# A change to a kernel

A Trainium2 kernel in raw Bass. Each change is traced through the code before it is run; then its result is given, and at the end why.

## The inputs

From the reference program:

~~~python
D_MODEL = 1024
BATCH = 1
SEQ = 256
DEPTH = 2
GRID_W = 64
N_META = 16
HEAD_DIM = 64
N_Q_HEADS = D_MODEL // HEAD_DIM
N_KV_HEADS = 4
GROUP = N_Q_HEADS // N_KV_HEADS
QKV_WIDTH = (N_Q_HEADS + 2 * N_KV_HEADS) * HEAD_DIM
Q_BLOCK = 128
ROPE_AXIS = HEAD_DIM // 2
ROPE_THETA = 10000.0
D_RNN = D_MODEL
N_RG_BLOCKS = 4
RG_BW = D_RNN // N_RG_BLOCKS
CONV_W = 4
CONV_LEFT = 2
RG_C = 8.0
D_FF = 2816
N_ATTN = (DEPTH + 1) // 2
N_REC = DEPTH // 2
NORM_EPS = 1e-6
kernel_name = "hybrid_gqa_rglru_macaron_encoder"
_drawn_inputs = setup_inputs
def setup_inputs(seed: int = 0) -> dict:
    key = jax.random.key(seed)
    ks = jax.random.split(key, 20)
    nrm = lambda k, shape, fan_in: jax.random.normal(k, shape, jnp.float32) * (fan_in ** -0.5)
    a0 = jax.random.uniform(ks[14], (N_REC, 2, D_RNN), jnp.float32, 0.9, 0.999)
    return {
        "x": jax.random.normal(ks[0], (BATCH, SEQ, D_MODEL), jnp.float32),
        "meta_tokens": jax.random.normal(ks[1], (N_META, D_MODEL), jnp.float32),
        "norm_gains": 1.0 + 0.05 * jax.random.normal(ks[2], (DEPTH, 6, D_MODEL), jnp.float32),
        "ffn_w_in": nrm(ks[3], (DEPTH, 2, D_MODEL, 2 * D_FF), D_MODEL),
        "ffn_w_out": nrm(ks[4], (DEPTH, 2, D_FF, D_MODEL), D_FF),
        "attn_w_qkv": nrm(ks[5], (N_ATTN, D_MODEL, QKV_WIDTH), D_MODEL),
        "attn_q_gain": 1.0 + 0.05 * jax.random.normal(ks[6], (N_ATTN, HEAD_DIM), jnp.float32),
        "attn_k_gain": 1.0 + 0.05 * jax.random.normal(ks[7], (N_ATTN, HEAD_DIM), jnp.float32),
        "attn_w_o": nrm(ks[8], (N_ATTN, N_Q_HEADS * HEAD_DIM, D_MODEL), N_Q_HEADS * HEAD_DIM),
        "rec_w_in": nrm(ks[9], (N_REC, D_MODEL, 2 * D_RNN), D_MODEL),
        "rec_conv_w": nrm(ks[10], (N_REC, CONV_W, D_RNN), CONV_W),
        "rec_conv_b": 0.01 * jax.random.normal(ks[11], (N_REC, D_RNN), jnp.float32),
        "rec_gate_w": nrm(ks[12], (N_REC, 2, 2, N_RG_BLOCKS, RG_BW, RG_BW), RG_BW),
        "rec_gate_b": 0.01 * jax.random.normal(ks[13], (N_REC, 2, 2, D_RNN), jnp.float32),
        "rec_lambda": jnp.log(a0) - jnp.log1p(-a0),
        "rec_w_out": nrm(ks[15], (N_REC, D_RNN, D_MODEL), D_RNN),
    }
def setup_inputs(seed=0):
    import zlib
    import numpy as np
    out = dict(_drawn_inputs(seed))
    spreads = {}
    factors = {'rec_conv_b': 4.296, 'rec_gate_b': 34.252}
    for name, (base, spread) in spreads.items():
        noise = np.random.default_rng([zlib.crc32(name.encode()), seed]).standard_normal(out[name].shape)
        drawn = base * np.exp(spread * noise) if base else spread * noise
        out[name] = __import__('jax').numpy.asarray(drawn.astype(out[name].dtype))
    for name, factor in factors.items():
        out[name] = (out[name] * factor).astype(out[name].dtype)
    return out
~~~

## The kernel

This version passes the check below. Parts that the changes do not touch are left out, as marked.

~~~python
from contextlib import ExitStack
import numpy as np
import concourse.bass as bass
from concourse import mybir
ALU = mybir.AluOpType
ACT = mybir.ActivationFunctionType
F32 = mybir.dt.float32
F32R = mybir.dt.float32r
AX_X = mybir.AxisListType.X
P = 128
D = 1024
KC = D // P
SEQ = 256
META = 16
L = SEQ + META
# ... lines 16 to 20 left out
QT_N = D // P
# ... lines 22 to 25 left out
CONVL = 2
NB = 4
GRID_W = 64
THETA = 10000.0
EPS = 1e-6
EPS_SCALE = float(np.sqrt(D // P * EPS))
# ... lines 32 to 38 stand in the diff
FFN_IN_UNITS = FC
FFN_OUT_UNITS = 4 * len(OUT_K)
FFN_UNITS = FFN_IN_UNITS + FFN_OUT_UNITS
U_QKV = FFN_UNITS
U_WO = U_QKV + 6
U_FFN = [0, U_WO + 4, U_WO + 4 + FFN_UNITS, 0]
# ... lines 45 to 67 left out
    plan, last = [], {0: 0, 1: 0, 2: 0}
    for s in range(STEPS):
        banks = ((0, 1), (1, 2))[s % 2]
        plan.append((banks, max(last[b] for b in banks)))
# ... lines 72 to 77 left out
    tile, half = divmod(q - 1, 2)
# ... lines 79 to 88 left out
def shape_constants():
    c = np.zeros((P, C_N), np.float32)
    c[:, C_ID:C_ID + P] = np.eye(P)
    half = HD // 2
# ... lines 93 to 99 left out
    c[:, C_ONES] = 1.0 / D
    inv = (np.float32(1.0) / (np.float32(THETA) ** (np.arange(0, half, 2, dtype=np.float32) / np.float32(half)))).astype(np.float32)
    pos = np.arange(SEQ)
    zeros = np.zeros(META, np.float32)
# ... lines 104 to 111 left out
def build(nc, x, meta, gains, ffn_in, ffn_out, w_qkv, q_gain, k_gain, w_o, rec_in, conv_w, conv_b,
          gate_w, gate_b, lam, rec_out, consts, out):
    ctx = ExitStack()
    with ctx:
        def sb(name, shape, dt=F32):
            return ctx.enter_context(nc.sbuf_tensor(name, shape, dt))
        def sem(name):
            return ctx.enter_context(nc.semaphore(name))
        h = sb("h", [P, KC, L])
        with nc.sbuf_tensor("rout_x", [P, 2, KC * L], F32) as rout_x:
            pass
        xh, xl = sb("xh", [P, KC, L], F32R), sb("xl", [P, KC, L], F32R)
        raw = sb("raw", [P, WEIGHT_SLOTS, UNIT_TILES * P])
        with nc.sbuf_tensor("rout_w", [P, 2, WEIGHT_SLOTS, UNIT_TILES * P], F32) as rout_w:
            pass
        wh = sb("wh", [P, WEIGHT_SLOTS, UNIT_TILES * P], F32R)
        wl = sb("wl", [P, WEIGHT_SLOTS, UNIT_TILES * P], F32R)
# ... lines 129 to 138 left out
        hrest = sb("hrest", [P, 2 * META])
# ... lines 140 to 159 left out
        with nc.sbuf_tensor("ah", [P, FC, L], F32R) as ah, nc.sbuf_tensor("al", [P, FC, L], F32R) as al:
            pass
        with nc.sbuf_tensor("tok_in", [P, 3, D], F32) as tok_in, nc.sbuf_tensor("vrow", [96, 2, P], F32) as vrow:
            pass
        with nc.sbuf_tensor("qt", [P, QT_N, L], F32) as qt, nc.sbuf_tensor("kd", [P, NKV, L], F32) as kd, \
                nc.sbuf_tensor("vt", [KT, 3, NKV * HD], F32) as vt, nc.sbuf_tensor("pt", [KT, 2, 2, 2, 3, L], F32) as pt:
            pass
        with nc.sbuf_tensor("xc", [P, NB, 2, L], F32) as xc, nc.sbuf_tensor("gr", [P, BLOCKS_HELD, 2, 2, L], F32) as gr, \
                nc.sbuf_tensor("gi", [P, BLOCKS_HELD, 2, 2, L], F32) as gi, nc.sbuf_tensor("gw", [P, BLOCKS_HELD, 2, 2, L], F32) as gw:
            pass
        ctx.enter_context(nc.sbuf_tensor("region", [P, 2 * FC * L], F32))
        with nc.psum_tensor("score_odd", [P, 2, 512], F32) as score_odd, nc.psum_tensor("flipped", [P, 3, 512], F32) as flipped, \
                nc.psum_tensor("weighed", [P, 512], F32) as weighed, nc.psum_tensor("score_even", [P, 2, 512], F32) as score_even:
            pass
        bank = [ctx.enter_context(nc.psum_tensor(f"bank{i}", [P, 512], F32)) for i in range(8)]
        SUM_POST, SUM_PRE = bank[6], bank[7]
        SC = 384
        QSUM, ROTB, QSCALE = bank[5], bank[3], bank[6]
        U_VAL = U_QKV + 5
        def qk_bank(t):
            return {2: bank[2], 3: bank[4]}.get(t, bank[t % 2])
        def value_part(c):
            return bank[4][0:KT, 0:256] if c == 2 else bank[2][0:KT, 256 * c:256 * c + 256]
# ... lines 183 to 193 left out
        def row_start(t):
            return t % 2 * (L + META)
        def row_parts(t):
            a = row_start(t)
            if t % 2:
                return (a, slice(0, 2 * P)), (a - META, slice(2 * P, L))
            return ((a, slice(0, L)),)
        h_tok, y_tok = (v[:, :, :].rearrange("p c l -> p (c l)")[:, 0:2 * D].rearrange("p (t c) -> p t c", t=2) for v in (mg, tmp))
        last_gain = prow[:, :, :].rearrange("p c l -> p (c l)")[:, 0:D]
        junk = pad[:, :, :].rearrange("p c l -> p (c l)")[:, 0:D // 2]
        gates_used = sem("gates_used")
        s_in, s_vec = sem("gains_landed"), sem("vectors_landed")
# ... lines 206 to 212 stand in the diff
        lam_a, lam_v = sem("lambda_act"), sem("lambda_dve")
        h_ready, xh_ready, x_ready = sem("h_ready"), sem("xh_ready"), sem("x_ready")
        hsq_ready, hacc_step, pre_sum, pre_root, rc_ready, r_spread, r_ready = (sem(n) for n in (
            "hsq_ready", "hacc_step", "pre_sum", "pre_root", "rc_ready", "r_spread", "r_ready"))
        gu_done, gate_scaled, silu_done, up_scaled, a_full, ah_ready, a_ready = (sem(n) for n in (
            "gu_done", "gate_scaled", "silu_done", "up_scaled", "a_full", "ah_ready", "a_ready"))
        proj_done, sq_ready, mg_ready, acc_step, post_sum, post_root, h_scaled, hacc_set, root_inverted, h_restored = (sem(n) for n in (
            "proj_done", "sq_ready", "mg_ready", "acc_step", "post_sum", "post_root", "h_scaled", "hacc_set", "root_inverted", "h_restored"))
        qk_done, q_squared, q_gained, q_sum, q_step, q_root, q_rot, q_partner, q_cos, q_sin, q_roped, q_spread, q_final = (sem(n) for n in (
            "qk_done", "q_squared", "q_gained", "q_sum", "q_step", "q_root", "q_rot", "q_partner", "q_cos", "q_sin", "q_roped", "q_spread", "q_final"))
        v_done, rsq_ready, v_ready, k_dup = (sem(n) for n in ("v_done", "rsq_ready", "v_ready", "k_dup"))
        s_done, nmax_ready, p_exp, p_inv, p_norm, t_done, pt_ready, pv_done, oh_ready, o_ready = (sem(n) for n in (
            "s_done", "nmax_ready", "p_exp", "p_inv", "p_norm", "t_done", "pt_ready", "pv_done", "oh_ready", "o_ready"))
        xr_done, pad_zero, xr_scaled, conv_step = (sem(n) for n in ("xr_done", "pad_zero", "xr_scaled", "conv_step"))
        rout_landed = [sem(f"rout_landed{i}") for i in range(4)]
        g_done, sig_done, exp_done, tanh_done, rec_step, root_done, ix_done, b_done, scan_done, ysum_done = (sem(n) for n in (
            "g_done", "sig_done", "exp_done", "tanh_done", "rec_step", "root_done", "ix_done", "b_done", "scan_done", "ysum_done"))
        e_done, e_scaled, gelu_done, y_full = (sem(n) for n in ("e_done", "e_scaled", "gelu_done", "y_full"))
        s_out, s_gain = sem("out_stored"), sem("last_gain_landed")
        h_turned, h_turned_copied = sem("h_turned"), sem("h_turned_copied")
        last_unit_used, y_done, y_squared, y_sum, y_root, y_gained = (sem(n) for n in (
            "last_unit_used", "y_done", "y_squared", "y_sum", "y_root", "y_gained"))
        y_factor, out_ready = sem("y_factor"), [sem("out_ready0"), sem("out_ready1")]
        vec_ready = sem("vec_ready")
        norm_q_sum, norm_q_root, norm_q_ready, shift_ready, rest_doubled = (sem(n) for n in (
            "norm_q_sum", "norm_q_root", "norm_q_ready", "shift_ready", "rest_doubled"))
        s_vin, wh_half, w_half = (sem(n) for n in ("norm_gains_landed", "wh_half", "w_half"))
        landed_at, count = [], [0] * WEIGHT_SLOTS
        for u in range(UNITS):
            if U_ROUT <= u < U_FFN[3]:
                landed_at.append(None)
# ... lines 244 to 246 left out
            landed_at.append(count[u % WEIGHT_SLOTS])
        def slot(u):
            return u % WEIGHT_SLOTS
        E0_SLOT = slot(U_REC + REC_ORDER.index("e0"))
        ROUT_W = (rout_w[:, 0, E0_SLOT, :], rout_w[:, 1, E0_SLOT, :], rout_x[:, 0, 0:UNIT_TILES * P], rout_x[:, 1, 0:UNIT_TILES * P])
        ROUT_BANKS = (0, 1, 4, 5)
        def rout_dst(c):
            o = (L - META) * (c // 4)
            return bank[ROUT_BANKS[c % 4]][:, o:o + L - META]
# ... lines 256 to 261 left out
        PROJ_T0 = [META if n >= 4 else 0 for n in range(NPROJ)]
        FFN_T0 = [0, 0, 0, META]
        ACC = 9
        def last_bank(half, t):
            return bank[(4, 2)[half] + t]
# ... lines 267 to 270 left out
        REC_BANKS = {"x0": bank[0:2], "x1": bank[2:4], "x2": bank[4:6], "x3": bank[2:4],
                     "e0": bank[4:6], "e1": bank[2:4], "e2": bank[4:6], "e3": bank[2:4]}
        GATE_BANKS = (bank[6], bank[7], bank[0], bank[1])
        block = ctx.enter_context(nc.Block())
        @block.sync
        def _(sp):
            def load(u, it, kn, src):
                if u >= WEIGHT_SLOTS:
                    sp.wait_ge(w_ready, u - WEIGHT_SLOTS + 1 + WEIGHT_SLOTS * it)
                dst = raw[:, slot(u), 0:kn * 256].rearrange("p (k c) -> p k c", k=kn)
                sp.dma_start(dst, src).then_inc(landed[slot(u)], 16)
            def ffn(n):
                u0 = U_FFN[n]
                vin = ffn_in[n // 2, n % 2].rearrange("(k p) c -> p k c", p=P)
                vout = ffn_out[n // 2, n % 2].rearrange("(k p) c -> p k c", p=P)
                def pair(u, it, col):
# ... lines 287 to 295 stand in the diff
                    pair(u0, 0, 0)
                    pair(u0 + 2, 0, 256)
                if n == 0:
                    vectors()
                with sp.Fori(0, 4) as it:
                    pair(u0 + 4, it, 512 * it + 512)
# ... lines 302 to 306 left out
                with sp.Fori(0, 4) as it:
                    k0 = 0
                    for j, kn in enumerate(OUT_K):
                        load(u0 + FFN_IN_UNITS + j, it, kn, vout[:, k0:k0 + kn, bass.ds(256 * it, 256)])
                        k0 += kn
            def last_out(vout):
                sp.wait_ge(pv_done, 2 * NKV)
                sp.wait_ge(xr_done, KC)
                sp.dma_start(last_gain, gains[1, 5:6, :].broadcast_to([P, D])).then_inc(s_gain, 16)
                for half in range(2):
                    for j, kn in enumerate(LAST_K):
                        u = U_LAST + len(LAST_K) * half + j
                        sp.wait_ge(w_ready, u - WEIGHT_SLOTS + 1)
                        dst = raw[:, slot(u), 0:kn * 512].rearrange("p (k c) -> p k c", k=kn)
                        sp.dma_start(dst, vout[:, 4 * j:4 * j + kn, 512 * half:512 * half + 512]).then_inc(landed[slot(u)], 16)
            def vectors():
                sp.dma_start(vrow[V_CONVW:V_CONVB, 1, :], conv_w.rearrange("j (c p) -> (j c) p", p=P)).then_inc(s_vec, 16)
                sp.dma_start(vrow[V_CONVB:V_GATEB, 1, :], conv_b.rearrange("(c p) -> c p", p=P)).then_inc(s_vec, 16)
                sp.dma_start(vrow[V_GATEB:V_LAM, 1, :], gate_b.rearrange("d g (c p) -> (d g c) p", p=P)).then_inc(s_vec, 16)
                sp.dma_start(vrow[V_LAM:V_QG, 1, :], lam.rearrange("d (c p) -> (d c) p", p=P)).then_inc(s_vec, 16)
                for row, gain in ((V_QG, q_gain), (V_KG, k_gain)):
                    sp.dma_start(vrow[row:row + 1, 1, :].rearrange("a (n p) -> a n p", n=2),
                                 gain.rearrange("(a b p) -> a b p", a=1, b=1).broadcast_to([1, 2, HD])).then_inc(s_vec, 16)
# ... lines 330 to 339 stand in the diff
                load(U_QKV + j, 0, KC, v[:, :, c0:c0 + 256])
            v = w_o.rearrange("(k p) c -> p k c", p=P)
            for j in range(4):
                load(U_WO + j, 0, KC, v[:, :, 256 * j:256 * j + 256])
            ffn(1)
            ffn(2)
            v = rec_in.rearrange("(k p) c -> p k c", p=P)
            for j, what in enumerate(REC_ORDER):
                n, u = int(what[1]), U_REC + j
                if j >= WEIGHT_SLOTS and REC_ORDER[j - WEIGHT_SLOTS][0] == "g":
                    sp.wait_ge(g_done, 8 * int(REC_ORDER[j - WEIGHT_SLOTS][1]) + 8)
                else:
                    sp.wait_ge(w_ready, u - WEIGHT_SLOTS + 1)
                if what[0] == "g":
                    dst = raw[:, slot(u), :].rearrange("p (g k c) -> p g k c", g=4, k=2)
                    for g in range(4):
                        sp.dma_start(dst[:, g], gate_w[g // 2, g % 2, n].rearrange("(k p) c -> p k c", p=P)).then_inc(landed[slot(u)], 16)
                else:
                    c0 = (D if what[0] == "x" else 0) + 256 * n
                    dst = raw[:, slot(u), :].rearrange("p (k c) -> p k c", k=KC)
                    sp.dma_start(dst, v[:, :, c0:c0 + 256]).then_inc(landed[slot(u)], 16)
            v = rec_out.rearrange("(k p) c -> p k c", p=P)
            vin = ffn_in[1, 1].rearrange("(k p) c -> p k c", p=P)
            def out_weights(j):
                sp.dma_start(ROUT_W[j].rearrange("p (k c) -> p k c", k=KC), v[:, :, 256 * j:256 * j + 256]).then_inc(rout_landed[j], 16)
            def next_input(j, col):
                u = U_FFN[3] + j
                sp.dma_start(raw[:, slot(u), :].rearrange("p (k c) -> p k c", k=KC), vin[:, :, col:col + 256]).then_inc(landed[slot(u)], 16)
            sp.wait_ge(e_done, 2)
            out_weights(0)
            out_weights(1)
            sp.wait_ge(g_done, 8 * 3)
            next_input(0, 0)
            sp.wait_ge(w_ready, U_REC + REC_ORDER.index("e2") + 1)
            next_input(1, FF)
            sp.wait_ge(g_done, 8 * 4)
            next_input(2, 256)
            sp.wait_ge(w_ready, U_REC + REC_ORDER.index("e3") + 1)
            next_input(3, FF + 256)
            sp.wait_ge(e_done, KC)
# ... lines 380 to 382 left out
            for t in range(2):
                for half in range(2):
                    cols = slice(D // 2 * half, D // 2 * (half + 1))
                    sp.wait_ge(out_ready[t], half + 1)
                    sp.dma_start(out[t * P:(t + 1) * P, cols], h_tok[:, t, cols]).then_inc(s_out, 16)
            sp.wait_ge(s_out, 16 * 4)
        @block.tensor
        def _(pe):
            def product(dst, u, tile, mh, ml, first, last):
                a = wh[:, slot(u), tile * P:(tile + 1) * P]
                b = wl[:, slot(u), tile * P:(tile + 1) * P]
# ... lines 394 to 396 left out
            def keep_warm(products, dst):
                for _ in range(products):
                    pe.matmul(dst[:, 0:P], ident, ident, start=True, stop=True)
            def chunk(tiles, k, norm, t0, done=None):
                pe.wait_ge(xh_ready, KC * norm + k + 1)
                if done is not None and k == KC - 1:
                    pe.wait_ge(x_ready, KC * norm + KC)
                    for dst, u, tile in tiles:
                        product(dst, u, tile, xh[:, k, t0:L], xl[:, k, t0:L], False, True).then_inc(done, 1)
                    return
                for dst, u, tile in tiles:
                    a, b = (v[:, slot(u), tile * P:(tile + 1) * P] for v in (wh, wl))
                    pe.matmul(dst, b, xh[:, k, t0:L], start=k == 0, stop=False)
                    pe.matmul(dst, a, xh[:, k, t0:L], start=False, stop=False)
                pe.wait_ge(x_ready, KC * norm + k + 1)
# ... lines 412 to 429 stand in the diff
                    for g in range(heads):
                        w = cols[:, heads * c + g:heads * c + g + 1].broadcast_to([KT, size])
                        last = pe.matmul(dst[g * size:(g + 1) * size, a:a + KT], w, ident[0:KT, 0:KT], start=True, stop=True)
                return last
            def mean_of_h(n):
                pe.wait_ge(hacc_step, 8 * n + 8)
                for c, a in enumerate(KTOK):
                    last = pe.matmul(SUM_PRE[0:KT, SC + c:SC + c + 1], hacc[:, a:a + KT], mean_w, start=True, stop=True)
                last.then_inc(pre_sum, 1)
            def spread_r(n):
                pe.wait_ge(rc_ready, n + 1)
                if n == 5:
                    for t in range(2):
                        pe.matmul(SUM_PRE[:, SC + 3 + t:SC + 4 + t], root[:, META + t * P:META + (t + 1) * P], ident[:, 0:1], start=True, stop=True)
                spread(SUM_PRE, rc_pre).then_inc(r_spread, 1)
            def ffn(n):
                u0, f0, x0, t0, pj = U_FFN[n], n * FC, X_OF_FFN[n] * KC, FFN_T0[n], X_OF_FFN[n]
                tiles = [[(bank[ffn_banks(m)[part]][:, t0:L], u0 + part, m) for m in range(2)] for part in range(2)]
                if n == 0:
                    first_tiles(tiles[0])
# ... lines 450 to 456 stand in the diff
                for m in range(2):
                    last[-2 + m].then_inc(gu_done, 1)
                if n == 0:
                    pe.wait_ge(s_vec, 16 * 6)
                    pe.transpose(bank[6][:, 0:VB], vrow[0:VB, 1, :], ident[0:VB, 0:VB]).then_inc(vecs_t, 1)
                def mtile(u, it, m, banks, f, before):
                    if before is not None:
                        pe.wait_ge(up_scaled, before + 1 + WEIGHT_SLOTS * it)
                    for part in range(2):
                        if m == 0:
                            pe.wait_ge(w_ready, u + 1 + part + WEIGHT_SLOTS * it)
                        for k in range(KC):
                            last = product(bank[banks[part]][:, t0:L], u + part, 2 * k + m,
                                           xh[:, k, t0:L], xl[:, k, t0:L], k == 0, k == KC - 1)
                            if f == f0 + 2 and (part, k) == ((0, 2) if n else (0, 7)):
                                mean_of_h(X_OF_FFN[n])
                            if f == f0 + 2 and (part, k) == ((0, 6) if n else (1, 2)):
# ... lines 474 to 480 left out
                def gates_ahead():
                    for part in range(2):
                        pe.wait_ge(w_ready, u0 + 3 + part)
                        for m in (2, 3):
                            if part and m == 3:
                                pe.wait_ge(up_scaled, f0 + 1)
                            for k in range(KC):
                                last = product(bank[ffn_banks(m, n)[part]][:, t0:L], u0 + 2 + part, 2 * k + m - 2,
                                               xh[:, k, t0:L], xl[:, k, t0:L], k == 0, k == KC - 1)
                                if (part, m, k) == (0, 3, 3):
                                    mean_of_h(X_OF_FFN[n])
                                if (part, m, k) == (1, 2, 0):
                                    spread_r(X_OF_FFN[n])
                            if part:
                                last.then_inc(gu_done, 1)
                        if part == 0:
# ... lines 497 to 518 left out
                def group(g, it, banks, check):
                    k0 = 0
                    for j, kn in enumerate(OUT_K):
                        pe.wait_ge(w_ready, v0 + 4 * g + j + 1 + WEIGHT_SLOTS * it)
                        for m in range(2):
                            if check and j == 0:
                                pe.wait_ge(mg_ready, 8 * pj + 2 * g + m - 1 + 2 * it)
                            for k in range(kn):
                                if g == 0 and m == 0:
                                    pe.wait_ge(a_ready, f0 + k0 + k + 1)
                                last = product(bank[banks[m]][:, t0:L], v0 + 4 * g + j, 2 * k + m,
                                               ah[:, k0 + k, t0:L], al[:, k0 + k, t0:L],
                                               k0 + k == 0, k0 + k == FC - 1)
# ... lines 532 to 535 left out
                        k0 += kn
# ... lines 537 to 541 left out
            def mean_of_projection(pj):
# ... lines 543 to 547 left out
                keep_warm(9, bank[3] if pj == 4 else bank[5])
            def projection(pj, u0, ready, step, part):
                t0 = PROJ_T0[pj]
                ahead = 3 if pj == 1 else 0
                if ahead:
                    pe.wait_ge(w_ready, u0 + 2)
# ... lines 554 to 556 left out
                for g in range(4):
                    pe.wait_ge(w_ready, u0 + g + 1)
# ... lines 559 to 561 left out
                    for k, m in order:
                        if g == 3 and k == 0:
                            pe.wait_ge(mg_ready, 8 * pj + m + 1)
                        if g == 0 and m == 0:
                            pe.wait_ge(ready, k // step + 1)
# ... lines 567 to 578 left out
            def last_out(f0):
# ... lines 580 to 590 left out
                for half in range(2):
                    for j in range(n - 1 - half):
                        pe.wait_ge(w_ready, U_LAST + n * half + j + 1)
# ... lines 594 to 597 left out
                    pe.wait_ge(w_ready, U_LAST + n * half + n)
# ... lines 599 to 603 left out
            def attention():
                pe.wait_ge(w_ready, U_QKV + 2)
# ... lines 606 to 673 left out
                def weigh(s):
# ... lines 675 to 678 left out
                    cols = slice(P, L) if half else slice(0, P)
# ... lines 680 to 696 left out
                for t in range(4, QKT):
                    if t % 2 == 0:
                        pe.wait_ge(w_ready, U_QKV + t // 2 + 1)
# ... lines 700 to 733 left out
                pe.wait_ge(w_ready, U_VAL + 1)
# ... lines 735 to 763 left out
            def begin_wo(k0, k1):
                pe.wait_ge(w_ready, U_WO + 1)
                if k0 == 0:
                    pe.wait_ge(p_exp, first_tile(STEPS - 1))
                for k in range(k0, k1):
                    pe.wait_ge(o_ready, k + 1)
                    for m in range(2):
                        product(bank[PROJ_BANKS[1][0][m]][:, 0:L], U_WO, 2 * k + m, xh[:, k, :], xl[:, k, :], k == 0, False)
            def exact(dst, w, x, first, last):
                n = x.shape[-1] // 2
                for half in range(2):
                    cols = slice(half * n, half * n + n)
                    done = pe.matmul(dst[:, cols], w, x[:, cols], start=first and half == 0, stop=last, skip_group_check=True)
                return done
            def recurrent():
                t0 = PROJ_T0[4]
                banks_read = {"x3": (xr_scaled, 4), "e0": (xr_scaled, 6), "e1": (xr_scaled, 8), "e2": (e_scaled, 2), "e3": (e_scaled, 4)}
                pe.wait_ge(w_ready, U_REC + 2)
# ... lines 782 to 786 left out
                for j, what in enumerate(REC_ORDER[2:], 2):
                    n, u = int(what[1]), U_REC + j
                    if what[0] == "g":
                        if n == 0:
                            keep_warm(4, bank[6])
                        pe.wait_ge(landed[slot(u)], landed_at[u])
                        pe.wait_ge(conv_step, 2 * CONVW * (n + 1))
                        for o in range(8 * n, 8 * n + 8):
# ... lines 795 to 797 left out
                            for k in range(2):
                                tile = (g * 2 + k) * 2 + m
                                last = exact(GATE_BANKS[o % 4][:, 0:L], raw[:, slot(u), tile * P:(tile + 1) * P], xc[:, n, k, :], k == 0, k == 1)
                            last.then_inc(g_done, 1)
                    else:
                        x_part = what[0] == "x"
                        a = 0 if x_part else t0
                        pe.wait_ge(w_ready, u + 1)
                        if what in banks_read:
                            pe.wait_ge(*banks_read[what])
                        for m in range(2):
                            for k in range(KC):
                                last = product(REC_BANKS[what][m][:, a:L], u, 2 * k + m,
                                               xh[:, k, a:L], xl[:, k, a:L], k == 0, k == KC - 1)
# ... lines 812 to 816 left out
            def recurrent_out():
                for c, k0, k1 in ROUT_PLAN:
                    g, m = divmod(c, 2)
                    if k0 == 0:
# ... lines 821 to 825 left out
                    if k1 == KC and c >= 4:
                        pe.wait_ge(mg_ready, 8 * 4 + c - 3)
                    for k in range(k0, k1):
# ... lines 829 to 831 left out
                    if k1 == KC:
                        last.then_inc(proj_done, 1)
                mean_of_projection(4)
            pe.wait_ge(pad_zero, 1)
            for _ in range(WARM):
                pe.matmul(bank[0][:, 0:P], pad[:, 0, 0:P], pad[:, 0, 0:P], start=True, stop=True)
            pe.wait_ge(s_in, 16)
            for c in range(KC):
# ... lines 840 to 846 stand in the diff
                    last = pe.transpose(bank[4 + c % 4][:, a:a + n], tok_in[0:n, t, c * P:(c + 1) * P], ident[0:n, 0:n])
                last.then_inc(x_trans, 1)
# ... lines 849 to 855 stand in the diff
            ffn(1)
            ffn(2)
            recurrent()
            recurrent_out()
            ffn(3)
        @block.scalar
        def _(act):
            def high(u, it, kn=KC, freed=None, units=1):
                act.wait_ge(landed[slot(u)], landed_at[u] + 16 * it)
                if freed is not None:
                    act.wait_ge(*freed)
                act.activation(wh[:, slot(u), 0:kn * 256], raw[:, slot(u), 0:kn * 256], ACT.Copy).then_inc(wh_ready, units)
            def x_high(n, c):
                t0 = PROJ_T0[n - 1] if n else 0
                g = GAIN(*PRE_GAIN[n], c)
                act.wait_ge(h_ready, 8 * n + c + 1)
                act.activation(xh[:, c, t0:L], h[:, c, t0:L], ACT.Copy, scale=vec_a[:, g:g + 1]).then_inc(xh_ready, 1)
# ... lines 873 to 875 left out
            def make_x(n):
                for c in range(KC):
                    x_high(n, c)
                    if n == 5 and c == 5:
                        split_half(U_FFN[3] + 2, 1).then_inc(wh_ready, 1)
                    h_square(n, c)
            def split_half(u, i):
                act.wait_ge(landed[slot(u)], landed_at[u])
                cols = slice(i * KC * P, (i + 1) * KC * P)
                return act.activation(wh[:, slot(u), cols], raw[:, slot(u), cols], ACT.Copy)
# ... lines 886 to 888 left out
            def square_tile(pj, m, b, it=0):
# ... lines 890 to 894 left out
                act.activation(sqb[:, m % 2, t0:L], bank[b][:, t0:L], ACT.Square).then_inc(sq_ready, 1)
                if isinstance(it, int):
                    act.activation(mg[:, m, t0:L], bank[b][:, t0:L], ACT.Copy, scale=gains_of[:, g:g + 1]).then_inc(mg_ready, 1)
                else:
                    act.activation(mg[:, bass.ds(2 * it + m, 1), t0:L].rearrange("p a l -> p (a l)"), bank[b][:, t0:L],
                                   ACT.Copy, scale=gains_of[:, bass.ds(2 * it + g, 1)]).then_inc(mg_ready, 1)
# ... lines 901 to 915 left out
            def lambda_exponents():
                act.wait_ge(vec_ready, 3)
# ... lines 918 to 920 left out
            def ffn(n, after):
# ... lines 922 to 928 left out
                def hidden_high(m, it=0):
                    b = m % 2
                    act.wait_ge(a_full, f0 + m + 1 + 4 * it)
                    act.activation(ah[:, m, t0:L] if isinstance(it, int) else
                                   ah[:, bass.ds(4 * it + m, 1), t0:L].rearrange("p a l -> p (a l)"),
                                   aa[:, b, t0:L], ACT.Copy).then_inc(ah_ready, 1)
                def pair(p, it=0):
# ... lines 936 to 938 left out
                    for j in range(2):
                        out_unit = 2 * p + j + 4 - FFN_IN_UNITS
                        high(u0 + 2 * p + j + 4, it, OUT_K[out_unit] if out_unit >= 0 and n < 3 else KC)
                root_of_h(X_OF_FFN[n])
                high(u0 + 4, 0, KC, (gu_done, f0 + 2))
# ... lines 944 to 946 left out
                high(u0 + 5, 0)
                hidden_high(0)
                hidden_high(1)
                if n == 3:
                    high(u0 + 6, 0, KC, (gates_used, 1))
# ... lines 952 to 997 left out
            def copy_h(i):
                t, half = divmod(i, 2)
                act.wait_ge(h_turned, i + 1)
                act.wait_ge(root_inverted, 5)
                act.activation(h_tok[:, t, 512 * half:512 * half + 512], bank[6][:, :], ACT.Copy, scale=root_tok[:, t:t + 1]).then_inc(h_turned_copied, 1)
            def last_out():
# ... lines 1004 to 1016 left out
                for t in range(2):
# ... lines 1018 to 1020 left out
                    act.activation(yrt[:, t, 1:2], ysq[:, t, 1:2], ACT.Sqrt, scale=4.0 / D, bias=yrt[:, t, 0:1]).then_inc(y_root, 1)
# ... lines 1022 to 1028 left out
            def attention():
                def squared(t):
# ... lines 1031 to 1042 left out
                    act.activation(qp[:, t % 2, :], qk_bank(t)[:, 0:L], ACT.Copy, scale=qg[:, g:g + 1]).then_inc(q_gained, 1)
# ... lines 1044 to 1099 left out
                def place(s):
# ... lines 1101 to 1112 left out
                    else:
# ... lines 1114 to 1116 left out
                        act.activation(dst, src, ACT.Copy).then_inc(pt_ready, 1)
# ... lines 1118 to 1124 left out
                high(U_WO + 3, 0)
                load_table(ACT.Sqrt)
            def recurrent():
                def unit_high(what, freed, units):
                    high(U_REC + REC_ORDER.index(what), 0, KC, freed, units)
# ... lines 1130 to 1195 left out
                high(U_FFN[3], 0, KC, (xr_done, 8), 5)
                high(U_FFN[3] + 1, 0, KC, (e_done, 6))
            def recurrent_out():
                t0 = PROJ_T0[4]
                for m in range(KC):
                    g = GAIN(*POST_GAIN[4], m)
                    act.wait_ge(proj_done, 8 * 4 + m + 1)
                    act.wait_ge(acc_step, ACC * 4 + m + 1)
                    act.activation(sqb[:, m % 2, t0:L], rout_dst(m), ACT.Square).then_inc(sq_ready, 1)
                    act.activation(mg[:, m, t0:L], rout_dst(m), ACT.Copy, scale=vec_a[:, g:g + 1]).then_inc(mg_ready, 1)
                split_half(U_FFN[3] + 2, 0)
# ... lines 1207 to 1240 stand in the diff
            attention()
            projection(1, U_WO)
            make_x(2)
            high(U_WO + 3 + 4, 0)
            ffn(1, True)
            make_x(3)
            high(U_FFN[1] + FFN_UNITS + 3, 0)
# ... lines 1248 to 1252 left out
            high(U_FFN[3] + 3, 0, KC, (e_done, 8))
            ffn(3, False)
        @block.vector
        def _(dve):
            def low(u, it, kn=KC, units=1):
                dve.wait_ge(wh_ready, u + 1 + WEIGHT_SLOTS * it)
                w = raw[:, slot(u), 0:kn * 256]
                dve.tensor_tensor(wl[:, slot(u), 0:kn * 256], w, wh[:, slot(u), 0:kn * 256].bitcast(F32), ALU.subtract).then_inc(w_ready, units)
            def low_x(n, c):
                t0 = PROJ_T0[n - 1] if n else 0
                g = GAIN(*PRE_GAIN[n], c)
                dve.wait_ge(xh_ready, 8 * n + c + 1)
                dve.scalar_tensor_tensor(xl[:, c, t0:L], h[:, c, t0:L], vec_a[:, g:g + 1], xh[:, c, t0:L].bitcast(F32),
                                         ALU.mult, ALU.subtract).then_inc(x_ready, 1)
# ... lines 1267 to 1283 left out
            def residual(pj):
# ... lines 1285 to 1291 left out
                def add(c):
                    dve.wait_ge(h_scaled, 8 * pj + c + 1)
                    dve.tensor_tensor(h[:, c, t0:L], h[:, c, t0:L], mg[:, c, t0:L], ALU.add).then_inc(h_ready, 1)
                for c in range(KC):
                    scale(c)
                    add(c)
                    if c >= 1:
                        low_x(n, c - 1)
                low_x(n, KC - 1)
                if n == 5:
                    low(U_FFN[3] + 2, 0)
                sum_squares(n)
            def sum_squares(n):
                t0 = PROJ_T0[n - 1] if n else 0
                dve.wait_ge(hsq_ready, 8 * n + KC)
                dve.tensor_tensor(tmp[:, 4:8, t0:L], tmp[:, 4:8, t0:L], tmp[:, 0:4, t0:L], ALU.add).then_inc(hacc_step, 1)
                dve.wait_ge(hacc_step, 8 * n + 1)
                dve.tensor_tensor(tmp[:, 4:6, t0:L], tmp[:, 4:6, t0:L], tmp[:, 6:8, t0:L], ALU.add).then_inc(hacc_step, 1)
                dve.wait_ge(hacc_step, 8 * n + 2)
                if n == 0:
                    dve.tensor_tensor(hacc[:, :], tmp[:, 4, :], tmp[:, 5, :], ALU.add).then_inc(hacc_step, KC - 2)
                    return
                dve.wait_ge(hacc_set, n)
                dve.tensor_tensor(tmp[:, 4, t0:L], tmp[:, 4, t0:L], tmp[:, 5, t0:L], ALU.add).then_inc(hacc_step, 1)
                dve.wait_ge(hacc_step, 8 * n + 3)
                dve.tensor_tensor(hacc[:, t0:L], hacc[:, t0:L], tmp[:, 4, t0:L], ALU.add).then_inc(hacc_step, KC - 3)
            def ffn(n, after):
# ... lines 1319 to 1326 left out
                if n == 0:
                    dve.wait_ge(vecs_t, 2)
                    dve.tensor_copy(vec_b[:, :], bank[6][:, 0:VB]).then_inc(vec_ready, 1)
                def scaled(m, it=0):
# ... lines 1331 to 1335 left out
                    dve.tensor_tensor(gp[:, b, t0:L], bank[banks[0]][:, t0:L], r[:, t0:L], ALU.mult).then_inc(gate_scaled, 1)
                    dve.tensor_tensor(up[:, b, t0:L], bank[banks[1]][:, t0:L], r[:, t0:L], ALU.mult).then_inc(up_scaled, 1)
# ... lines 1338 to 1344 left out
                def tile_low(m, it=0):
# ... lines 1346 to 1352 left out
                    dve.tensor_tensor(d, aa[:, b, t0:L], s, ALU.subtract).then_inc(a_ready, 1)
# ... lines 1354 to 1396 left out
                if n == 0:
                    dve.wait_ge(vec_ready, 3)
# ... lines 1399 to 1403 left out
            def last_out():
                def gained(half, t):
                    cols = slice(512 * half, 512 * half + 512)
                    dve.wait_ge(y_squared, 2 * half + t + 1)
                    dve.wait_ge(s_gain, 16)
                    dve.tensor_tensor(y_tok[:, t, cols], last_bank(half, t)[:, :], last_gain[:, cols], ALU.mult).then_inc(y_gained, 1)
                for i in range(6):
                    low(U_LAST + 4 + i, 0)
                for t in range(2):
                    dve.wait_ge(y_squared, t + 1)
                    dve.tensor_scalar(yrt[:, t, 0:1], ysq[:, t, 0:1], 4.0 / D, 4.0 * EPS, ALU.mult, ALU.add).then_inc(y_sum, 1)
# ... lines 1415 to 1418 left out
                for t in range(2):
# ... lines 1420 to 1423 left out
                    for half in range(2):
                        cols = slice(512 * half, 512 * half + 512)
# ... lines 1426 to 1437 left out
            def attention():
# ... lines 1439 to 1474 left out
                dve.tensor_copy(hrest[:, :].rearrange("p (i m) -> p i m", i=2),
                                hacc[:, L - META:L].rearrange("p (o m) -> p o m", o=1).broadcast_to([P, 2, META])).then_inc(rest_doubled, 1)
# ... lines 1477 to 1522 left out
                def out_split(pair):
                    dve.wait_ge(pv_done, pair + 1)
                    dve.tensor_copy(xh[:, pair, :], weighed[:, 0:L]).then_inc(oh_ready, 1)
                    dve.wait_ge(oh_ready, pair + 1)
                    dve.tensor_tensor(xl[:, pair, :], weighed[:, 0:L], xh[:, pair, :].bitcast(F32), ALU.subtract).then_inc(o_ready, 1)
# ... lines 1528 to 1556 left out
            def recurrent():
# ... lines 1558 to 1632 left out
                s, t = slice(2 * last, 2 * last + 2), slice(PROJ_T0[4], L)
# ... lines 1634 to 1661 left out
                link(dve.tensor_scalar(m0, vec_b[:, V_LAM:V_QG], -1.0, 0.0, ALU.mult, ALU.max))
                link(dve.scalar_tensor_tensor(m0, p, 2.0, m0, ALU.mult, ALU.add))
                link(dve.tensor_scalar(c4[:, :, :].rearrange("p d c -> p (d c)"), m0, 4.0, None, ALU.mult))
                link(dve.tensor_scalar(c8[:, :, :].rearrange("p d c -> p (d c)"), m0, -8.0, None, ALU.mult))
                link(dve.tensor_scalar(qg[:, 0:1], vec_b[:, V_QG:V_QG + 1], HD ** -0.5, None, ALU.mult))
                link(dve.tensor_copy(qg[:, 1:2], vec_b[:, V_KG:V_KG + 1]))
# ... lines 1668 to 1699 stand in the diff
            ffn(1, True)
            ffn(2, True)
            clear_sum()
            dve.memset(pad[:, :, 0:CONVL], 0.0).then_inc(pad_zero, 1)
            dve.memset(pad[:, :, CONVL + L:], 0.0).then_inc(pad_zero, 1)
            recurrent()
# ... lines 1706 to 1708 left out
        def _(pool):
            def restore(n):
                t0 = PROJ_T0[n]
                pool.wait_ge(root_inverted, n)
                pool.wait_ge(x_ready, 8 * n + 8)
# ... lines 1714 to 1716 left out
            def rotary():
# ... lines 1718 to 1722 left out
                def roped(t):
# ... lines 1724 to 1727 left out
                    for a, cols in row_parts(t) if t >= KT_N else ():
                        a += 2 * L * ((t - KT_N) // 2)
                        n = cols.stop - cols.start
                        last = pool.tensor_tensor(qt_row[:, a:a + n], qc[:, t % 2, cols], pad[:, t % 2, cols], ALU.add)
# ... lines 1732 to 1741 left out
            def recurrent():
# ... lines 1743 to 1750 left out
                def y_gated(n):
                    pool.wait_ge(gelu_done, n + 1)
                    pool.wait_ge(ysum_done, n + 1)
                    s, t = slice(2 * n, 2 * n + 2), slice(PROJ_T0[4], L)
# ... lines 1755 to 1774 left out
_OUT = (1, SEQ, D)
# ... lines 1776 to 1791 left out
~~~

## The check

Each version is built for the chip and then run in the instruction-level simulator with its race detector on. The run must end, and the outputs must be finite and agree with the reference within bounds. A version can fail by a data race, a semaphore race, a deadlock, NaN or inf, wrong values, a read of memory that it has not written, or a refusal by the build. The simulator fills memory that was never written with NaN and refuses most reads of bytes that still belong to an earlier tile.

## Change 1, to the kernel above

~~~diff
--- before.py
+++ after.py
@@ -32,7 +32,8 @@
 WEIGHT_SLOTS = 4
 UNIT_TILES = 16
 OUT_K = (6, 6, 5, 5)
-TOK = [(0, P), (P, P), (2 * P, L - 2 * P)]
+TT = 96
+TOK = [(0, TT), (TT, TT), (2 * TT, L - 2 * TT)]
 KT = 96
 KTOK = [0, KT, L - KT]
 OVERLAP = 2 * KT - KTOK[2]
@@ -206,7 +207,7 @@
         table_loaded, warm_set = sem("table_loaded"), sem("warm_set")
         s_rope = sem("rotary_tables_landed")
         s_xin = [sem("left_tokens_landed"), sem("right_tokens_landed")]
-        first_landed = sem("first_half_landed")
+        quarter_landed = [sem(f"first_unit_quarter{i}_landed") for i in range(2)]
         landed = [sem(f"landed{i}") for i in range(WEIGHT_SLOTS)]
         wh_ready, w_ready, out_unit_used = sem("wh_ready"), sem("w_ready"), sem("out_unit_used")
         vecs_t, x_trans = sem("vecs_transposed"), sem("x_transposed")
@@ -287,9 +288,9 @@
                     load(u, it, KC, vin[:, :, bass.ds(col, 256)])
                     load(u + 1, it, KC, vin[:, :, bass.ds(col + FF, 256)])
                 if n == 0:
-                    for part, done in enumerate((first_landed, landed[0])):
-                        sp.dma_start(raw[:, 0, 1024 * part:1024 * part + 1024].rearrange("p (k c) -> p k c", k=KC // 2),
-                                     vin[:, 4 * part:4 * part + 4, 0:256]).then_inc(done, 16)
+                    for k0, k1, done in ((0, 2, quarter_landed[0]), (2, 4, quarter_landed[1]), (4, 8, landed[0])):
+                        sp.dma_start(raw[:, 0, 256 * k0:256 * k1].rearrange("p (k c) -> p k c", k=k1 - k0),
+                                     vin[:, k0:k1, 0:256]).then_inc(done, 16)
                     load(1, 0, KC, vin[:, :, FF:FF + 256])
                     pair(2, 0, 256)
                 elif n < 3:
@@ -330,10 +331,10 @@
                 sp.dma_start(cst[:, C_ROT:C_N], consts[:, C_ROT:C_N]).then_inc(s_rope, 16)
             for half in range(2):
                 cols = slice(D // 2 * half, D // 2 * (half + 1))
-                sp.dma_start(tok_in[META:P, 0, cols], x[0:P - META, cols]).then_inc(s_xin[half], 16)
-                sp.dma_start(tok_in[:, 1, cols], x[P - META:2 * P - META, cols]).then_inc(s_xin[half], 16)
-                if half == 0:
-                    sp.dma_start(tok_in[0:L - 2 * P, 2, :], x[2 * P - META:SEQ, :]).then_inc(s_xin[0], 16)
+                sp.dma_start(tok_in[META:TT, 0, cols], x[0:TT - META, cols]).then_inc(s_xin[half], 16)
+                sp.dma_start(tok_in[0:TT, 1, cols], x[TT - META:2 * TT - META, cols]).then_inc(s_xin[half], 16)
+                if half:
+                    sp.dma_start(tok_in[0:L - 2 * TT, 2, cols], x[2 * TT - META:SEQ, cols]).then_inc(s_xin[half], 16)
             ffn(0)
             v = w_qkv.rearrange("(k p) c -> p k c", p=P)
             for j, c0 in enumerate((1024, 0, 256, 512, 768, 1280)):
@@ -412,18 +413,21 @@
                 return [pe.matmul(dst, wh[:, slot(u), tile * P:(tile + 1) * P], xl[:, k, t0:L], start=False, stop=k == KC - 1)
                         for dst, u, tile in tiles]
             def first_tiles(tiles):
-                for k in range(KC):
-                    if k % 4 == 0:
-                        pe.wait_ge(w_ready if k else w_half, 1)
-                    pe.wait_ge(xh_ready, k + 1)
-                    for dst, u, m in tiles:
-                        a, b = (v[:, slot(u), (2 * k + m) * P:(2 * k + m + 1) * P] for v in (wh, wl))
-                        pe.matmul(dst, b, xh[:, k, :], start=k == 0, stop=False)
-                        pe.matmul(dst, a, xh[:, k, :], start=False, stop=False)
-                for k in range(KC):
-                    pe.wait_ge(x_ready, k + 1)
-                    for dst, u, m in tiles:
-                        pe.matmul(dst, wh[:, slot(u), (2 * k + m) * P:(2 * k + m + 1) * P], xl[:, k, :], start=False, stop=k == KC - 1)
+                ready = {0: (w_half, 1), 2: (w_half, 2), 4: (w_ready, 1)}
+                for half in range(2):
+                    ks = range(KC // 2 * half, KC // 2 * half + KC // 2)
+                    for k in ks:
+                        if k in ready:
+                            pe.wait_ge(*ready[k])
+                        pe.wait_ge(xh_ready, k + 1)
+                        for dst, u, m in tiles:
+                            a, b = (v[:, slot(u), (2 * k + m) * P:(2 * k + m + 1) * P] for v in (wh, wl))
+                            pe.matmul(dst, b, xh[:, k, :], start=k == 0, stop=False)
+                            pe.matmul(dst, a, xh[:, k, :], start=False, stop=False)
+                    for k in ks:
+                        pe.wait_ge(x_ready, k + 1)
+                        for dst, u, m in tiles:
+                            pe.matmul(dst, wh[:, slot(u), (2 * k + m) * P:(2 * k + m + 1) * P], xl[:, k, :], start=False, stop=k == KC - 1)
             def spread(dst, cols, heads=1):
                 size = P // heads
                 for c, a in enumerate(KTOK):
@@ -450,7 +454,7 @@
                 for step in ([tiles[0] + tiles[1]] if n else tiles[1:]):
                     for k in range(KC):
                         if k == 0 and n == 0:
-                            pe.wait_ge(w_half, 2)
+                            pe.wait_ge(w_half, 3)
                         elif k == (0 if n else 4):
                             pe.wait_ge(w_ready, step[-1][1] + 1)
                         last = chunk([(dst, u, 2 * k + m) for dst, u, m in step], k, X_OF_FFN[n], t0)
@@ -840,7 +844,7 @@
                 if c == 0:
                     pe.wait_ge(s_xin[0], 64)
                 elif c == KC // 2:
-                    pe.wait_ge(s_xin[1], 32)
+                    pe.wait_ge(s_xin[1], 48)
                 if c >= 4:
                     pe.wait_ge(h_ready, c - 3)
                 for t, (a, n) in enumerate(TOK):
@@ -849,7 +853,7 @@
                 if c == 0:
                     pe.wait_ge(s_vin, 16)
                     pe.transpose(bank[3][:, 0:96], vrow[:, 0, :], ident[0:96, 0:96]).then_inc(vecs_t, 1)
-            keep_warm(4, bank[1])
+            keep_warm(1, bank[1])
             ffn(0)
             attention()
             projection(1, U_WO, o_ready, 1, lambda high, c: (xh if high else xl)[:, c, :])
@@ -1207,34 +1211,37 @@
                 root_of_projection(4)
             act.dma_start(tok_in[0:META, 0, :], meta).then_inc(s_xin[0], 16)
             act.dma_start(cst[:, 0:C_ROT], consts[:, 0:C_ROT]).then_inc(s_in, 16)
+            act.dma_start(tok_in[0:L - 2 * TT, 2, 0:D // 2], x[2 * TT - META:SEQ, 0:D // 2]).then_inc(s_xin[0], 16)
             act.dma_start(vrow[:, 0, :], gains.rearrange("l i (c p) -> (l i c) p", p=P)).then_inc(s_vin, 16)
             act.wait_ge(warm_set, 1)
             load_table(ACT.Sqrt)
-            act.wait_ge(vec_ready, 1)
-            def high_half(u, i):
-                if (u, i) == (0, 0):
-                    act.wait_ge(first_landed, 16)
-                else:
-                    act.wait_ge(landed[slot(u)], landed_at[u])
-                cols = slice(i * KC * P, (i + 1) * KC * P)
-                act.activation(wh[:, slot(u), cols], raw[:, slot(u), cols], ACT.Copy).then_inc(wh_ready if i else wh_half, 1)
-            for c in range(3):
-                x_high(0, c)
-            high_half(0, 0)
-            x_high(0, 3)
-            x_high(0, 4)
-            high_half(0, 1)
-            for c in range(5, KC):
+            def copy_h(c):
                 act.wait_ge(x_trans, c + 1)
                 act.wait_ge(h_ready, c)
                 act.activation(h[:, c, :], bank[4 + c % 4][:, 0:L], ACT.Copy).then_inc(h_ready, 1)
+            def high_part(u, k0, k1, arrived, done):
+                act.wait_ge(*arrived)
+                cols = slice(2 * P * k0, 2 * P * k1)
+                act.activation(wh[:, slot(u), cols], raw[:, slot(u), cols], ACT.Copy).then_inc(done, 1)
+            copy_h(1)
+            act.wait_ge(vec_ready, 1)
+            x_high(0, 0)
+            high_part(0, 0, 2, (quarter_landed[0], 16), wh_half)
+            x_high(0, 1)
+            x_high(0, 2)
+            high_part(0, 2, 4, (quarter_landed[1], 16), wh_half)
+            x_high(0, 3)
+            x_high(0, 4)
+            high_part(0, 4, 8, (landed[0], landed_at[0]), wh_ready)
+            for c in range(5, KC):
+                copy_h(c)
                 x_high(0, c)
-            high_half(1, 0)
-            high_half(1, 1)
+            high_part(1, 0, 4, (landed[slot(1)], landed_at[1]), wh_half)
+            high_part(1, 4, 8, (landed[slot(1)], landed_at[1]), wh_ready)
             high(2, 0)
-            high(3, 0)
             for c in range(KC):
                 h_square(0, c)
+            high(3, 0)
             ffn(0, True)
             make_x(1)
             high(U_FFN[0] + FFN_UNITS + 3, 0)
@@ -1668,32 +1675,35 @@
             dve.memset(warm[:, :], 1.0).then_inc(warm_set, 1)
             dve.memset(acc[:, :], 0.0).then_inc(acc_step, 2)
             dve.memset(pad[:, :, :], 0.0).then_inc(pad_zero, 1)
-            def low_half(u, i):
-                dve.wait_ge(wh_ready if i else wh_half, u + 1)
-                cols = slice(i * KC * P, (i + 1) * KC * P)
-                last = dve.tensor_tensor(wl[:, slot(u), cols], raw[:, slot(u), cols], wh[:, slot(u), cols].bitcast(F32), ALU.subtract)
-                last.then_inc(w_ready if i else w_half, 1)
+            def low_part(u, k0, k1, rounded, done):
+                dve.wait_ge(*rounded)
+                cols = slice(2 * P * k0, 2 * P * k1)
+                dve.tensor_tensor(wl[:, slot(u), cols], raw[:, slot(u), cols], wh[:, slot(u), cols].bitcast(F32), ALU.subtract).then_inc(done, 1)
             def copy_h(c):
                 dve.wait_ge(x_trans, c + 1)
                 dve.tensor_copy(h[:, c, :], bank[4 + c % 4][:, 0:L]).then_inc(h_ready, 1)
             copy_h(0)
             dve.wait_ge(vecs_t, 1)
             dve.tensor_copy(vec_a[:, :], bank[3][:, 0:96]).then_inc(vec_ready, 1)
-            for c in range(1, 5):
+            dve.wait_ge(h_ready, 2)
+            for c in range(2, 5):
                 copy_h(c)
-            low_half(0, 0)
+            low_part(0, 0, 2, (wh_half, 1), w_half)
             dve.wait_ge(vec_ready, 1)
             low_x(0, 0)
             low_x(0, 1)
-            low_half(0, 1)
-            for c in range(2, KC):
+            low_part(0, 2, 4, (wh_half, 2), w_half)
+            low_x(0, 2)
+            low_x(0, 3)
+            low_part(0, 4, 8, (wh_ready, 1), w_ready)
+            for c in range(4, KC):
                 low_x(0, c)
-            low_half(1, 0)
-            low_half(1, 1)
+            low_part(1, 0, 4, (wh_half, 3), w_half)
+            low_part(1, 4, 8, (wh_ready, 2), w_ready)
             dve.tensor_scalar(vec_h[:, :], vec_a[:, :], 0.5, None, ALU.mult).then_inc(vec_ready, 1)
             low(2, 0)
+            sum_squares(0)
             low(3, 0)
-            sum_squares(0)
             ffn(0, True)
             attention()
             projection(1, U_WO)
~~~

### Trace

1. The diff in order.
   - `TOK` becomes three pieces of 96, 96 and 80 tokens.
   - `first_landed` becomes two `quarter_landed` semaphores.
   - Unit 0 loads as k 0-2, 2-4 and 4-8 into `raw[:, 0]`.
   - Token DMAs follow `TT`. The third piece's left half moves to the scalar queue and its right half to `s_xin[1]`.
   - `first_tiles` runs by halves with `w_half` 1 and 2 and `w_ready` 1. The second part waits for `w_half` 3.
   - The `s_xin[1]` wait becomes 48, and `keep_warm` goes from 4 to 1.
   - Scalar prologue: new `copy_h(c)` and `high_part`, reordered work, and `high(3, 0)` after the squares.
   - Vector prologue: `low_part`, chunk 1's copy dropped, and `sum_squares(0)` moved before `low(3, 0)`.

2. Token geometry. L = 272, so the pieces are (0,96), (96,96), (192,80).
   - Piece 0: rows 0-15 are meta and rows 16-95 are x[0:80].
   - Piece 1: rows 0-95 are x[80:176].
   - Piece 2: rows 0-79 are x[176:256].
   - The transposes read `tok_in[0:n, t, ...]` with n = 96, 96, 80, so every row read is written. Output columns end at 272, within 512 of a bank.

3. Do the token counts reach their waits? `s_xin[0]` gets meta, piece 0 left, piece 1 left and the scalar queue's piece 2 left: 4 × 16 = 64. `s_xin[1]` gets three right halves: 48. Both waits ask for the full total, which the Trainium skill's "DMA: Bandwidth & Descriptors" requires before all data counts as landed. This closes.

4. Weight parts of unit 0. The DMAs write columns 0-511, 512-1023 and 1024-2047.
   - `high_part(0, 0, 2)` takes columns 0-511 after `quarter_landed[0]` 16. The next takes 512-1023 after `quarter_landed[1]` 16, and the third 1024-2047 after `landed[0]`.
   - `first_tiles` reads column (2k+m)·128. At k = 1, m = 1 that ends at 512, covered by `w_half` 1. At k = 3 it ends at 1024, covered by `w_half` 2. At k = 7 it ends at 2048, covered by `w_ready` 1.
   - Unit 1: `wh_half` 3 then `w_half` 3, and `wh_ready` 2 then `w_ready` 2. One engine increments each of them, so counts are monotone.

5. Accumulation in `first_tiles`. `start` is true only at k = 0 on the first product of each destination, and `stop` only at k = 7 in the second half. The xl products of k 0-3 now come before the hi products of k 4-7, which only reorders the sum. Two destinations use different banks, as before. Nothing is lost.

6. Prologue `h_ready` order, with two writers.
   - Vector `copy_h(0)` gives 1. Scalar `copy_h(1)` waits for `x_trans` 2 and `h_ready` 1 and gives 2. Vector waits for `h_ready` 2 and then gives 3, 4, 5. Scalar `copy_h(5)` waits for 5 and gives 6, then 7 and 8.
   - The tensor queue reuses bank 4 at c = 4 on `h_ready` 1 and bank 5 at c = 5 on `h_ready` 2. Each value has one possible source.

7. Can the prologue deadlock? Scalar `copy_h(1)` needs tensor c = 1. `vec_ready` 1 needs vector `copy_h(0)` and `vecs_t` 1, neither waiting on scalar beyond the DMAs that it issues before its first wait. Vector's `low_part(0,0,2)` waits for `wh_half` 1, which follows `x_high(0,0)`, needing only `h_ready` 1. `x_high(0,3)` and `x_high(0,4)` need 4 and 5, issued by vector before its first `low_part`. `sum_squares(0)` needs `hsq_ready` 8, and the squares now precede `high(3, 0)`; `low(3, 0)` follows `sum_squares(0)`. No cycle.

8. New names in the scalar function. The block already holds, at the same level as `high` and `x_high`:
   `def copy_h(i): t, half = divmod(i, 2); act.wait_ge(h_turned, i + 1) ... h_tok ... .then_inc(h_turned_copied, 1)`.
   The diff adds `def copy_h(c):` at that same indentation, further down. Is this a second function or a rebinding? Both are locals of one `_(act)`, so the later def replaces the earlier one. A nested function looks the name up when called, and the tail is reached through `ffn(3, False)`, the last call, after the rebinding. The call lines are left out, but the old `copy_h` is the printed producer of `h_turned_copied`, so its use likely lies in `ffn(3, False)`.

9. What the tail then emits for i = 0..3. Each call waits for `x_trans` i+1 (long met at 8) and `h_ready` i (long met). It reads `bank[4 + i % 4][:, 0:272]`, writes `h[:, i, :]` and increments `h_ready`. The waits `h_turned` i+1 and `root_inverted` 5 are gone, and so are the writes to `h_tok`.
   - i = 0 and 1 read banks 4 and 5, which `last_bank(0, t)` gives to the output products. i = 2 reads bank 6, where the tensor engine puts the turned h (the old copy read `bank[6]`). Nothing in the new call waits for either.
   - It overwrites `h[:, 0..3, :]`, the residual being turned. For i = 0, the only wait that tied scalar to that turning was `h_turned`, so write and transpose reads are unordered.

10. Does another order cover it? The exact tail placement is hidden. If the turning comes before the output products complete, scalar had to copy before waiting on those products, so that wait cannot order the new call with turning. If it comes later, a prior `y_done` cannot order transposes issued after it. Either way `h` and bank 6 accesses stand unordered. The Trainium skill's "PSUM — Partial Sum Buffer" asks for a semaphore guard by bank × quadrant between two engines.

11. The second consequence. `h_turned_copied` has no increment left in the printed code. All four turned groups share bank 6, so a later group or the vector tail must wait for it, and would stall for ever. `h_tok` would also lack the residual. That stall comes after scalar has already issued the unordered write of `h[:, 0, :]`, since its waits are already met.

12. Weighing. The start-up changes hold in counts, columns and ordering. The rebinding of scalar `copy_h` breaks the tail. It yields unordered accesses to `h` and PSUM banks first, and a stall on `h_turned_copied` afterwards. The race is expected to be flagged first, with the hang as the close alternative, since the tail's call and wait lines are left out.

Verdict before the run: it fails with a data race (chance of passing: 4 in 100).

### Result

The version failed with a data race.

~~~text
RaceCondition: Single-core race (core 0)
WRITE(h) without proper synchronization with prior op READ(h) which is PE instruction #6761, but this WRITE is only synchronized with PE instructions through #6760.
Prior Instruction I-6494 :  PE Matmult out=[dt.float32@bank6_set:[[512, 128], [1, 128]]] in=[dt.float32@cst_set:[[803, 128], [1, 128]], dt.float32@h_set+16:[[2176, 128], [1, 128]]] start_tensor_calc=True stop_tensor_calc=True is_transpose=True tile_size=(128, 128) tile_position=(0, 0) 
Current Instruction I-8799 : ACT Activation wait:S[h_ready]>=0 out=[dt.float32@h_set:[[2176, 128], [1, 272]]] in=[dt.float32@bank4_set:[[512, 128], [1, 272]], 0, 1, 0] func=ActivationFunctionType.Copy  update:S[h_ready]++1
~~~

## Trying a fix

Steps 8 and 9 found it: ACT I-8799 is the rebound `copy_h(0)`, writing `h` from `bank4` while PE I-6494 (#6761) transposes `h` into `bank6`; ACT is synchronized only through #6760. The prologue copy needs its own name, leaving the tail's function intact.

~~~diff
--- before.py
+++ after.py
@@ -1216,5 +1216,5 @@
             act.wait_ge(warm_set, 1)
             load_table(ACT.Sqrt)
-            def copy_h(c):
+            def place_tokens(c):
                 act.wait_ge(x_trans, c + 1)
                 act.wait_ge(h_ready, c)
@@ -1224,5 +1224,5 @@
                 cols = slice(2 * P * k0, 2 * P * k1)
                 act.activation(wh[:, slot(u), cols], raw[:, slot(u), cols], ACT.Copy).then_inc(done, 1)
-            copy_h(1)
+            place_tokens(1)
             act.wait_ge(vec_ready, 1)
             x_high(0, 0)
@@ -1235,5 +1235,5 @@
             high_part(0, 4, 8, (landed[0], landed_at[0]), wh_ready)
             for c in range(5, KC):
-                copy_h(c)
+                place_tokens(c)
                 x_high(0, c)
             high_part(1, 0, 4, (landed[slot(1)], landed_at[1]), wh_half)
~~~

The tail again gets the copy that waits for `h_turned` and `root_inverted`, reads `bank[6]`, writes `h_tok` and raises `h_turned_copied`. The prologue emits the same instructions under a new name, and the run had already passed it. The stall that the race hid should go as well. What remains open is the final comparison: `first_tiles` only reorders its sum, so a failure there is unlikely, as is a clash of the new name with a left-out line. Chance of passing: 94 in 100.

The patched version passed the check.

The run confirms the cure: the rename restores the tail's own copy and leaves the prologue's instructions as they were, so the change gives up nothing and no order is added. The patched version was not run on a chip. "The stall that the race hid" is a guess: no run showed a stall, and the lines that would wait on `h_turned_copied` are left out. No printed line shows a second place to mend.

## Why change 1 failed

By Python's scoping, two `def` lines with one name in the same enclosing function bind one local, and a nested function looks that name up when it is called. The tail's call lines are left out, but `ffn(3, False)` is the last scalar call, after the prologue has rebound the name. The message settles it: among the printed lines its `h_ready` >= 0 fits only `copy_h(0)` with the new body, and the prologue calls that body with 1 and 5 to 7.

Before the change, the tail's copy waited at `act.wait_ge(h_turned, i + 1)` before it read `bank[6]`, and it wrote `h_tok`, leaving `h` alone.

A run on a chip would be exposed too. By the message, the overwrite of `h` is not ordered with the transpose #6761 that reads it. Independently of timing, the turned `h` in `bank[6]` never reaches `h_tok` through this copy, so the output would be wrong if the run ended (not run).

The trace in hindsight. Step 8 decided it by comparing the two definitions and asking when the tail's call looks the name up. Step 9 then gave the exact form that the message shows. The tail's call sites and waits are left out, so steps 8 to 11 rest partly on them; the failing run confirms that the tail called the new body. Step 10's account of where the copies stand was a guess. The hang of step 11 was not run; in the patched version the increment of `h_turned_copied` returns and the run ends. The pass also bears out, for the simulator, the token, quarter-load and `h_ready` counts of steps 2 to 7.

To carry over. When a change adds a nested helper, search the whole enclosing engine function for the same name. A closure takes the definition that the name holds when the closure is called, together with that definition's waits and increments.
